# A change to a kernel

A Trainium2 kernel in Tile for eight cores. Each change is traced through the code before it is run; then its result is given, and at the end why.

## The inputs

From the reference program:

~~~python
D_MODEL = 1024
BATCH = 1
SEQ = 2048
DEPTH = 1
GRID_W = 64
CTX_LEN = 256
N_HEADS_A = 8
HEAD_DIM_A = 128
WIDTH_A = N_HEADS_A * HEAD_DIM_A
QKV_CONV = 3
CHUNK = 64
WIDTH_B = 1024
N_GROUPS_B = 8
CONV_B = 3
N_DIR = 2
SPLIT_SIZES = (3 * WIDTH_A, WIDTH_A, 2 * N_DIR * N_HEADS_A, WIDTH_B, WIDTH_B, WIDTH_B, WIDTH_B, D_MODEL, D_MODEL)
IN_COLS = sum(SPLIT_SIZES)
DN_ALPHA = (2.0 * DEPTH) ** 0.25
DN_BETA = (8.0 * DEPTH) ** -0.25
LN_EPS = 1e-5
RMS_EPS = 1e-6
L2_EPS = 1e-6
kernel_name = "hybrid_gdn_shortconv_dit_block"
_first_inputs = setup_float32
~~~

The reference program's inputs, by name, type and shape, before any split over the cores:

~~~text
x: bfloat16 [1, 2048, 1024]
c: bfloat16 [1, 1024]
ctx: bfloat16 [1, 256, 1024]
c_ctx: bfloat16 [1024]
w_mod: bfloat16 [1, 1024, 3072]
b_mod: bfloat16 [1, 3072]
w_in: bfloat16 [1, 1024, 10272]
b_in: bfloat16 [1, 10272]
conv_qkv_w: bfloat16 [1, 3, 3072]
a_log: bfloat16 [1, 2, 8]
dt_bias: bfloat16 [1, 2, 8]
o_norm_w: bfloat16 [1, 128]
conv_b_w: bfloat16 [1, 3, 1024]
conv_b_b: bfloat16 [1, 1024]
w_a: bfloat16 [1, 1024, 1024]
w_b: bfloat16 [1, 1024, 1024]
w_out: bfloat16 [1, 1024, 1024]
ln_g: bfloat16 [1, 1024]
ln_b: bfloat16 [1, 1024]
~~~

## The kernel

This version passes the check below.

~~~python
import math
import concourse.bass as bass
import concourse.tile as tile
from concourse import mybir
BF = mybir.dt.bfloat16
F32 = mybir.dt.float32
ACTF = mybir.ActivationFunctionType
ALU = mybir.AluOpType
GROUP = [list(range(8))]
LN_EPS = 1e-5
RMS_EPS = 1e-6
L2_EPS = 1e-6
ALPHA = 2.0 ** 0.25
def input_shard_spec():
    return {"w_mod": (None, None, ("core_a", "core_b", "hbm"))}
def kernel(tc, ins, outs):
    nc = tc.nc
    out = outs[0]
    x, c, ctx, c_ctx = ins["x"], ins["c"], ins["ctx"], ins["c_ctx"]
    w_mod, b_mod, w_in, b_in = ins["w_mod"], ins["b_mod"], ins["w_in"], ins["b_in"]
    conv_qkv_w, a_log, dt_bias = ins["conv_qkv_w"], ins["a_log"], ins["dt_bias"]
    o_norm_w, conv_b_w, conv_b_b = ins["o_norm_w"], ins["conv_b_w"], ins["conv_b_b"]
    w_a, w_b, w_out, ln_g, ln_b = ins["w_a"], ins["w_b"], ins["w_out"], ins["ln_g"], ins["ln_b"]
    V, A, P, G, SY = nc.vector, nc.scalar, nc.tensor, nc.gpsimd, nc.sync
    pid = nc.partition_id()
    ds = bass.ds
    from contextlib import ExitStack
    NOSYNC = mybir.DependencyInfo(mybir.DependencyClass.NoSync, mybir.DependencyReason.DATA)
    es = ExitStack()
    with es:
        const = es.enter_context(tc.sbuf_pool(name="const", bufs=1))
        big = es.enter_context(tc.sbuf_pool(name="big", bufs=1))
        wst = es.enter_context(tc.sbuf_pool(name="wst", bufs=4))
        tmp = es.enter_context(tc.sbuf_pool(name="tmp", bufs=2))
        psB = es.enter_context(tc.psum_pool(name="psB", bufs=2))
        psG = es.enter_context(tc.psum_pool(name="psG", bufs=2))
        psR = es.enter_context(tc.psum_pool(name="psR", bufs=2))
        psS = es.enter_context(tc.psum_pool(name="psS", bufs=1))
        phases = [[]]
        def next_phase(name):
            i = A.preload_act_table_set(name)
            for q in phases[-1]:
                tc.add_manual_dep(i.ins, q.name, NOSYNC, reason="act table order")
            phases.append([i.ins])
        def ph(i):
            tc.add_manual_dep(i.ins, phases[-1][0].name, NOSYNC, reason="act table order")
            phases[-1].append(i.ins)
            return i
        LNEXP, SILU = "natural_log_exp_and_others", "silu_and_others"
        next_phase(LNEXP)
        esM = ExitStack()
        pm = esM.enter_context(tc.sbuf_pool(name="pm", bufs=1, side="right"))
        esA = ExitStack()
        pa = esA.enter_context(tc.sbuf_pool(name="pa", bufs=1))
        prm0 = const.tile([32, 128], BF, name="prm0")
        prm = const.tile([128, 128], BF, name="prm")
        onesb = const.tile([128, 128], BF, name="onesb")
        ident = const.tile([128, 128], BF, name="ident")
        G.memset(onesb[:], 1.0)
        G.affine_select(ident[:], onesb[:], [[-1, 128]], ALU.is_equal, 0.0, base=0, channel_multiplier=1)
        G.memset(prm[:], 0.0)
        xo = pa.tile([128, 2, 1024], BF, name="xo")
        co = pa.tile([32, 1024], BF, name="co")
        wm = wst.tile([128, 8, 384], BF, name="wm", tag="wB")
        wA = pa.tile([128, 8, 4, 128], BF, name="wA")
        wab32 = const.tile([128, 8, 32], BF, name="wab32")
        al_b = const.tile([128, 2, 8], BF, name="al_b")
        dt_b = const.tile([128, 2, 8], BF, name="dt_b")
        bab_b = const.tile([128, 4, 8], BF, name="bab_b")
        A.dma_start(out=prm0[0:8, :], in_=c[0, :].rearrange("(r f) -> r f", f=128))
        SY.dma_start(out=xo[:, 0], in_=x[0, ds((pid + (pid // 4) * 8) * 128, 128), :])
        A.dma_start(out=prm0[8:16, :], in_=c_ctx[:].rearrange("(r f) -> r f", f=128))
        SY.dma_start(out=co[:], in_=ctx[0, ds(pid * 32, 32), :])
        A.dma_start(out=prm0[16:19, :], in_=b_mod[0, ds(pid * 384, 384)].rearrange("(r f) -> r f", f=128))
        SY.dma_start(out=wm[:], in_=w_mod[0].rearrange("(k p) n -> p k n", p=128))
        SY.dma_start(out=xo[:, 1], in_=x[0, ds((pid + 4) * 128, 128), :])
        G.dma_start(out=prm[33:81, :], in_=b_in[0, 4128:10272].rearrange("(r f) -> r f", f=128))
        G.dma_start(out=prm[19:23, :], in_=b_in[0, 0:4096].rearrange("(s c) -> s c", c=1024)[:, ds(pid * 128, 128)])
        G.dma_start(out=prm[23:32, :], in_=conv_qkv_w[0].rearrange("i (s c) -> (i s) c", c=1024)[:, ds(pid * 128, 128)])
        G.dma_start(out=prm[32:33, :], in_=o_norm_w[:, :])
        G.dma_start(out=prm[81:105, :], in_=conv_b_w[0].rearrange("i (r f) -> (i r) f", f=128))
        G.dma_start(out=prm[105:113, :], in_=conv_b_b[0, :].rearrange("(r f) -> r f", f=128))
        G.dma_start(out=al_b[:], in_=a_log[0].flatten().partition_broadcast(128).rearrange("p (d h) -> p d h", h=8))
        G.dma_start(out=dt_b[:], in_=dt_bias[0].flatten().partition_broadcast(128).rearrange("p (d h) -> p d h", h=8))
        G.dma_start(out=bab_b[:], in_=b_in[0, 4096:4128].partition_broadcast(128).rearrange("p (j h) -> p j h", h=8))
        segw = lambda s: w_in[0, :, 4128 + s * 1024:4128 + (s + 1) * 1024]
        def wload(src, h, after=None):
            w = wst.tile([128, 8, 512], BF, name="wB", tag="wB")
            if after is not None:
                V.tensor_copy(w[0:1, 0, 0:1], after)
            SY.dma_start(out=w[:], in_=src[:, h * 512:h * 512 + 512].rearrange("(k p) n -> p k n", p=128))
            return w
        SY.dma_start(out=wab32[:], in_=w_in[0, :, 4096:4128].rearrange("(k p) n -> p k n", p=128))
        for s in range(4):
            SY.dma_start(out=wA[:, :, s, :],
                         in_=w_in[0, :, s * 1024:(s + 1) * 1024].rearrange("(k p) n -> p k n", p=128)[:, :, ds(pid * 128, 128)])
        epsln = const.tile([128, 4], F32, name="eps")
        V.memset(epsln[:, 0:1], LN_EPS)
        V.memset(epsln[:, 1:2], L2_EPS)
        V.memset(epsln[:, 2:3], RMS_EPS)
        V.memset(epsln[:, 3:4], -0.5 * math.log(128.0))
        def ln_stats(src, np_, nm):
            st = tmp.tile([128, 2, 6], F32, name="st", tag="st")
            for i in range(2):
                V.bn_stats(st[:np_, i, :], src[:, i * 512:(i + 1) * 512])
            mv = tmp.tile([128, 4], F32, name="mv", tag="mv")
            V.bn_aggr(mv[:np_, 0:2], st[:np_])
            ph(A.activation(mv[:np_, 2:3], mv[:np_, 1:2], ACTF.Ln, bias=epsln[:np_, 0:1]))
            ph(A.activation(mv[:np_, 3:4], mv[:np_, 2:3], ACTF.Exp, scale=-0.5))
            return mv
        nTO = pa.tile([128, 8, 160], BF, name="nTO")
        nTM = pa.tile([128, 8, 128], BF, name="nTM")
        nO = pa.tile([128, 8, 8, 160], BF, name="nO")
        nM = pm.tile([128, 8, 8, 128], BF, name="nM")
        n_sb = pa.tile([128, 3, 1024], BF, name="n_sb")
        def normed(i, src, np_, mv):
            V.tensor_scalar(n_sb[:np_, i, :], src, mv[:np_, 0:1], mv[:np_, 3:4], ALU.subtract, ALU.mult)
            pt = psR.tile([128, 8, 128], BF, name="pt", tag="r")
            for k in range(8):
                P.transpose(pt[:, k, :np_], n_sb[:np_, i, k * 128:(k + 1) * 128], ident[:np_, :np_])
            return pt
        def gather(dst, src, stream):
            with tc.collective(replica_groups=GROUP, shared_outs=[dst[:]], sems=1, stream=stream) as cc:
                (recv,) = cc.sems
                inc = cc.remote_dma_broadcast_einops(dst[:], src[:], remote_sem=recv, repeat="R p k t -> S p R k t")
                cc.wait_inc(recv, inc, acquire=[dst[:]])
        ET = mybir.EngineType
        with tc.manual_schedule(engines={ET.DVE, ET.Activation, ET.PE}):
            mvO = ln_stats(xo[:, 0, :], 128, 0)
            pp = psG.tile([128, 128], BF, name="pp", tag="g")
            P.transpose(pp[:, 0:19], prm0[0:19, :], ident[0:19, 0:19])
            pcm = const.tile([128, 32], F32, name="pcm")
            V.tensor_copy(pcm[:, 0:19], pp[:, 0:19])
            sc_e = const.tile([128, 16], F32, name="sc_e")
            ph(A.activation(sc_e[:], pcm[:, 0:16], ACTF.Exp, scale=-1.0))
            ptO = normed(1, xo[:, 0, :], 128, mvO)
            V.tensor_scalar(sc_e[:], sc_e[:], 1.0, None, ALU.add)
            V.reciprocal(sc_e[:], sc_e[:])
            scb = const.tile([128, 8, 2], BF, name="scb")
            V.tensor_mul(scb[:].rearrange("p k j -> p j k"), sc_e[:].rearrange("p (j k) -> p j k", j=2),
                         pcm[:, 0:16].rearrange("p (j k) -> p j k", j=2))
            mps = psG.tile([128, 3, 2], F32, name="mps", tag="g")
            for j in range(3):
                for k in range(8):
                    P.matmul(mps[:, j, :], wm[:, k, j * 128:(j + 1) * 128], scb[:, k, :], start=(k == 0), stop=(k == 7))
            modT = const.tile([128, 3, 2], F32, name="modT")
            modi = V.tensor_add(modT[:], mps[:], pcm[:, 16:19].unsqueeze(2).to_broadcast([128, 3, 2]))
            mod = const.tile([128, 8, 3, 2], F32, name="mod")
            with tc.collective(replica_groups=GROUP, shared_outs=[mod[:]], sems=1, stream="m") as cc:
                (recv,) = cc.sems
                inc = cc.remote_dma_broadcast_einops(mod[:], modT[:], remote_sem=recv, repeat="R p j c -> S p R j c")
                cc.wait_inc(recv, inc, acquire=[mod[:]])
            modf = mod[:].rearrange("p r j c -> p (r j) c")
            mvC = ln_stats(co[:, :], 32, 1)
            V.tensor_copy(nTO[:, 0:4, 32:160], ptO[:, 0:4])
            A.copy(nTO[:, 4:8, 32:160], ptO[:, 4:8])
            ptC = normed(0, co[:, :], 32, mvC)
            V.tensor_copy(nTO[:, :, 0:32], ptC[:, :, 0:32])
            gather(nO, nTO, "n")
            mvM = ln_stats(xo[:, 1, :], 128, 2)
            ptM = normed(2, xo[:, 1, :], 128, mvM)
            nTi = V.tensor_copy(nTM[:, 0:4], ptM[:, 0:4])
            A.copy(nTM[:, 4:8], ptM[:, 4:8])
            gather(nM, nTM, "n2")
        def lateP(i):
            tc.add_manual_dep(i.ins, nTi.ins.name, NOSYNC, reason="startup order")
            return i
        ones_ms = const.tile([128, 128], BF, name="ones_ms")
        onesf = const.tile([128, 128], F32, name="onesf")
        ut = const.tile([128, 128], F32, name="ut")
        lt = const.tile([128, 128], F32, name="lt")
        sel = const.tile([128, 3, 128], BF, name="sel")
        masks = const.tile([128, 3, 128], BF, name="masks")
        mbd = const.tile([128, 4, 32], BF, name="mbd")
        E16 = const.tile([128, 16, 32], BF, name="E16")
        lateP(G.memset(ones_ms[:], 1.0 / 128))
        lateP(G.memset(onesf[:], 1.0))
        lateP(G.affine_select(ut[:], onesf[:], [[1, 128]], ALU.is_ge, 0.0, base=0, channel_multiplier=-1))
        lateP(G.affine_select(lt[:], onesf[:], [[-1, 128]], ALU.is_ge, 0.0, base=0, channel_multiplier=1))
        for g in range(3):
            lateP(G.affine_select(sel[:, g], onesb[:], [[0, 128]], ALU.is_ge, 0.0, base=-32 * g, channel_multiplier=1))
            lateP(G.affine_select(sel[:, g], sel[:, g], [[0, 128]], ALU.is_ge, 0.0, base=32 * g + 2, channel_multiplier=-1))
        R6 = const.tile([128, 12, 128], BF, name="R6")
        lateP(G.memset(R6[:], 0.0))
        mneg = const.tile([128, 4, 128], BF, name="mneg")
        zb_ = pa.tile([128, 2, 128], BF, name="zb_")
        lateP(G.memset(zb_[:], 0.0))
        lateP(G.affine_select(mneg[:, 0:2], zb_[:], [[0, 2], [1, 128]], ALU.is_ge, -1e30, base=0, channel_multiplier=-1))
        lateP(G.affine_select(mneg[:, 2:4], zb_[:], [[0, 2], [-1, 128]], ALU.is_ge, -1e30, base=0, channel_multiplier=1))
        s8 = pa.tile([128, 16, 8], BF, name="s8")
        s32 = pa.tile([128, 4, 32], BF, name="s32")
        def same(dst, nb, B):
            lateP(G.affine_select(dst[:], onesb[:].rearrange("p (b f) -> p b f", f=B), [[-B, nb], [0, B]], ALU.is_ge, 0.0, base=0, channel_multiplier=1))
            lateP(G.affine_select(dst[:], dst[:], [[B, nb], [0, B]], ALU.is_ge, 0.0, base=B - 1, channel_multiplier=-1))
        same(s8, 16, 8)
        same(s32, 4, 32)
        s8f = s8[:].rearrange("p b f -> p (b f)")
        s32f = s32[:].rearrange("p b f -> p (b f)")
        pp = psG.tile([128, 128], BF, name="pp", tag="g")
        lateP(P.transpose(pp[:], prm[:], ident[:]))
        pc = const.tile([128, 128], F32, name="pc")
        V.tensor_copy(pc[:], pp[:])
        pch = const.tile([128, 80], F32, name="pch")
        V.tensor_scalar(pch[:], pc[:, 33:113], 0.5, None, ALU.mult)
        sc1 = const.tile([128, 8, 2], F32, name="sc1")
        V.tensor_scalar(sc1[:], modf[:, 8:16, :], 1.0, None, ALU.add)
        shb = const.tile([128, 8, 2], BF, name="shb")
        V.tensor_copy(shb[:], modf[:, 0:8, :])
        wab = const.tile([128, 8, 4], BF, name="wab")
        late = lambda i: tc.add_manual_dep(i.ins, modi.ins.name, NOSYNC, reason="startup order")
        late(V.tensor_copy(wab[:].unsqueeze(3), wab32[:].rearrange("p k (j h) -> p k j h", h=8)[:, :, :, ds(pid, 1)]))
        sml = const.tile([128, 8], F32, name="sml")
        late(V.tensor_copy(sml[:, 0:2].unsqueeze(2), al_b[:, :, ds(pid, 1)]))
        late(V.tensor_copy(sml[:, 2:4].unsqueeze(2), dt_b[:, :, ds(pid, 1)]))
        late(V.tensor_copy(sml[:, 4:8].unsqueeze(2), bab_b[:, :, ds(pid, 1)]))
        ph(A.activation(sml[:, 0:2], sml[:, 0:2], ACTF.Exp))
        V.tensor_add(sml[:, 4:6], sml[:, 4:6], sml[:, 2:4])
        def colblocks(src, mov, fn, after=None):
            for h in range(2):
                w = src[h] if isinstance(src, list) else wload(src, h, after)
                for j in range(0, 4, 2):
                    ps = psB.tile([128, 2, 256], F32, name="ps", tag="mm")
                    for jj in range(2):
                        for k in range(8):
                            P.matmul(ps[:, jj], w[:, k, (j + jj) * 128:(j + jj + 1) * 128], mov[:, k, :], start=(k == 0), stop=(k == 7))
                    with tc.high_priority():
                        fn(4 * h + j, ps)
        bia = lambda s, j: pc[:, 33 + s * 8 + j:34 + s * 8 + j]
        biah = lambda s, j: pch[:, s * 8 + j:s * 8 + j + 1]
        zsB = big.tile([128, 8, 256], BF, name="zsB", tag="zsB")
        tg = [big.tile([128, 8, 256], BF, name=f"tg{i}") for i in range(2)]
        wX = pm.tile([128, 8, 4, 128], BF, name="wX")
        wC = pa.tile([128, 8, 3, 128], BF, name="wC")
        wabm = const.tile([128, 2, 8, 4], BF, name="wabm")
        for j in range(2):
            V.tensor_mul(wabm[:, j], wab[:], sc1[:, :, j].unsqueeze(2).to_broadcast([128, 8, 4]))
        for k in range(8):
            V.tensor_scalar(wC[:, k], wA[:, k, 0:3], sc1[:, k, 1:2], None, ALU.mult)
        for k in range(8):
            wxi = V.tensor_scalar(wX[:, k], wA[:, k], sc1[:, k, 0:1], None, ALU.mult)
        bps = psG.tile([128, 4, 2], F32, name="bps", tag="g")
        for s in range(4):
            for k in range(8):
                P.matmul(bps[:, s, :], wA[:, k, s, :], shb[:, k, :], start=(k == 0), stop=(k == 7))
        biasA = const.tile([128, 4, 2], F32, name="biasA")
        V.tensor_add(biasA[:], bps[:], pc[:, 19:23].unsqueeze(2).to_broadcast([128, 4, 2]))
        babp = psG.tile([128, 2, 4], F32, name="babp", tag="g")
        for j in range(2):
            for k in range(8):
                P.matmul(babp[:, j, :], shb[:, k, j:j + 1].to_broadcast([128, 128]), wab[:, k, :], start=(k == 0), stop=(k == 7))
        bab = const.tile([128, 2, 4], F32, name="bab")
        V.tensor_add(bab[:], babp[:], sml[:, 4:8].unsqueeze(1).to_broadcast([128, 2, 4]))
        hB = big.tile([128, 8, 256], BF, name="hB", tag="hB")
        for k in range(8):
            for dst, src in ((hB[:, k, 0:128], nTO[:, k, 32:160]), (hB[:, k, 128:256], nTM[:, k, :])):
                A.activation(dst, src, ACTF.Identity, scale=sc1[:, k, 0:1], bias=modf[:, k, 0:1])
        nC = pa.tile([128, 8, 8, 32], BF, name="nC")
        nci = V.tensor_copy(nC[:], nO[:, :, :, 0:32].rearrange("p r k t -> p k r t"))
        tc.add_manual_dep(nci.ins, wxi.ins.name, NOSYNC, reason="startup order")
        def lateD(i):
            tc.add_manual_dep(i.ins, nci.ins.name, NOSYNC, reason="startup order")
        lateD(V.tensor_sub(masks[:, 0, :], ident[:], s8f))
        lateD(V.tensor_sub(masks[:, 1, :], s8f, s32f))
        lateD(V.tensor_sub(masks[:, 2, :], s32f, onesb[:]))
        lateD(V.tensor_copy(mbd[:], s32[:]))
        e1 = pa.tile([128, 32], F32, name="e1")
        lateD(V.tensor_reduce(e1[:], ident[:].rearrange("p (b f) -> p f b", f=32), mybir.AxisListType.X, ALU.add))
        lateD(V.tensor_copy(E16[:], e1[:].unsqueeze(1).to_broadcast([128, 16, 32])))
        abp = psS.tile([128, 18, 4], F32, name="abp", tag="s0")
        def ab_logits(ch):
            for k in range(8):
                xc = ch - 2
                if ch < 2:
                    l = nC[:, k, 4 * ch:4 * ch + 4].rearrange("p r t -> p (r t)")
                elif 4 <= xc < 12:
                    l = nM[:, xc - 4, k, :]
                else:
                    l = nO[:, xc if xc < 4 else xc - 8, k, 32:160]
                P.matmul(abp[:, ch, :], l, wabm[:, 0 if ch >= 2 else 1, k, :], start=(k == 0), stop=(k == 7))
        for ch in list(range(2, 6)) + list(range(14, 18)) + [0, 1]:
            ab_logits(ch)
        qkv = big.tile([128, 3, 2304], BF, name="qkv")
        zs = big.tile([128, 2048], BF, name="zs")
        cw = lambda s, i: pc[:, 23 + 3 * i + s:24 + 3 * i + s]
        dgw = pm.tile([128, 3, 3, 128], BF, name="dgw")
        for s in range(3):
            lateP(G.tensor_mul(dgw[:, s], ident[:].unsqueeze(1).to_broadcast([128, 3, 128]),
                         pc[:, 23 + s:30 + s:3].unsqueeze(2).to_broadcast([128, 3, 128])))
        ux = [pm.tile([128, 8, 66], BF, name=f"ux{i}") for i in range(6)]
        uc = [pa.tile([128, 258], BF, name=f"uc{i}") for i in range(3)]
        for t in uc:
            lateP(G.memset(t[:, 0:258:257], 0.0))
        for t in ux:
            lateP(G.memset(t[:, :, 0:66:65], 0.0))
        def conv(s, dst, u, n, pool, tag):
            pv = pool.tile([128, 512], F32, name="pv", tag=tag)
            o = pv[:, 0:n] if n == 256 else pv[:].rearrange("p (r t) -> p r t", t=64)
            for i in range(3):
                mv_ = u[:, i:i + n] if n == 256 else u[:, :, i:i + 64]
                P.matmul(o, dgw[:, s, i], mv_, start=(i == 0), stop=(i == 2))
            ph(A.activation(dst, pv[:, 0:n], ACTF.Silu))
        later = []
        sn = [0]
        def stag():
            sn[0] += 1
            return f"s{sn[0] % 2}"
        def proj_ctx():
            for s in range(3):
                ps = psG.tile([128, 512], F32, name="ps", tag="g")
                for k in range(8):
                    P.matmul(ps[:, 0:256].rearrange("p (r t) -> p r t", t=32), wC[:, k, s, :], nC[:, k], start=(k == 0), stop=(k == 7))
                A.activation(uc[s][:, 1:257], ps[:, 0:256], ACTF.Identity, bias=biasA[:, s, 1:2])
                later.append((qkv[:, s, 0:256], s, uc[s], 256))
        uxn = [0]
        def act_add(o, i_, b_):
            A.activation(o, i_, ACTF.Identity, bias=b_)
        def dve_add(o, i_, b_):
            V.tensor_scalar(o, i_, b_, None, ALU.add)
        def proj(src, sl0, off, ch0, pool, tag, addb, direct=False):
            for s in range(4):
                ps = pool.tile([128, 512], F32, name="ps", tag=tag)
                for k in range(8):
                    P.matmul(ps[:].rearrange("p (r t) -> p r t", t=128), wX[:, k, s, :], src[:, sl0:sl0 + 4, k, off:off + 128],
                             start=(k == 0), stop=(k == 7))
                if s == 3:
                    zv = zs[:, ch0 * 128:ch0 * 128 + 512]
                    if direct:
                        ph(A.activation(zv, ps[:], ACTF.Silu, bias=biasA[:, 3, 0:1]))
                        continue
                    with tc.high_priority():
                        addb(zv, ps[:], biasA[:, 3, 0:1])
                    later.append((zv, None, None, 512))
                    continue
                u = ux[uxn[0] % 6]
                uxn[0] += 1
                with tc.high_priority() if not direct else ExitStack():
                    addb(u[:, :, 1:65], ps[:].rearrange("p (r t) -> p r t", t=64), biasA[:, s, 0:1])
                later.append((qkv[:, s, 256 + ch0 * 128:256 + ch0 * 128 + 512], s, u, 512))
                if direct:
                    convs(True)
        def dve_conv(sg, dst, u):
            t0 = tmp.tile([128, 8, 64], BF, name="t0", tag="sq")
            V.tensor_scalar(t0[:], u[:, :, 0:64], cw(sg, 0), None, ALU.mult)
            t1 = tmp.tile([128, 8, 64], BF, name="t1", tag="rn")
            V.scalar_tensor_tensor(t1[:], u[:, :, 1:65], cw(sg, 1), t0[:], ALU.mult, ALU.add)
            dv = dst.rearrange("p (r t) -> p r t", t=64)
            V.scalar_tensor_tensor(dv, u[:, :, 2:66], cw(sg, 2), t1[:], ALU.mult, ALU.add)
            ph(A.activation(dst, dst, ACTF.Silu))
        def convs(dve=False, pool=None):
            for dst, sg, u, n in later:
                if dve:
                    dve_conv(sg, dst, u)
                    continue
                if u is None:
                    ph(A.activation(dst, dst, ACTF.Silu))
                else:
                    conv(sg, dst, u, n, pool or psR, stag() if pool else "r")
            later.clear()
        proj_ctx()
        for ch in range(6, 14):
            ab_logits(ch)
        lg_in = const.tile([128, 2, 9, 4], F32, name="lg_in")
        abv = abp[:].rearrange("p (b t) (k d) -> p d k b t", t=2, d=2)
        bv = bab[:].rearrange("p c (k d) -> p c d k", d=2)
        for d in range(2):
            td = slice(2 * d, 2 * d + 2)
            V.tensor_add(lg_in[:, :, 1:9, td], abv[:, d, :, 8:0:-1, :] if d else abv[:, d, :, 1:9, :],
                         bv[:, 0, d].unsqueeze(2).unsqueeze(3).to_broadcast([128, 2, 8, 2]))
            V.tensor_add(lg_in[:, :, 0, td], abv[:, d, :, 0, :], bv[:, 1, d].unsqueeze(2).to_broadcast([128, 2, 2]))
        V.tensor_scalar(lg_in[:, 1], lg_in[:, 1], -1.0, None, ALU.mult)
        xin = lg_in[:].rearrange("p a b t -> p (a b t)")
        def ct(nm, shape=(128, 72), dt=F32):
            return (const if nm == "sp" else pa).tile(list(shape), dt, name=nm)
        ab_, ee, ss, s2, ac, sp = ct("ab_"), ct("ee"), ct("ss"), ct("s2"), ct("ac"), ct("sp")
        V.scalar_tensor_tensor(ab_[:], xin, -1.0, xin, ALU.mult, ALU.max)
        ph(A.activation(ee[:], ab_[:], ACTF.Exp, scale=-1.0))
        V.tensor_scalar(ss[:], ee[:], 2.0, None, ALU.add)
        V.reciprocal(ss[:], ss[:])
        V.tensor_mul(ss[:], ss[:], ee[:])
        V.tensor_mul(s2[:], ss[:], ss[:])
        V.tensor_scalar(ac[:], s2[:], 1.0 / 13, None, ALU.mult)
        for cf in (1.0 / 11, 1.0 / 9, 1.0 / 7, 1.0 / 5, 1.0 / 3):
            V.scalar_tensor_tensor(ac[:], ac[:], cf, s2[:], ALU.add, ALU.mult)
        V.scalar_tensor_tensor(ac[:], ac[:], 1.0, ss[:], ALU.add, ALU.mult)
        V.tensor_scalar(sp[:], xin, 0.0, None, ALU.max)
        V.scalar_tensor_tensor(sp[:], ac[:], 2.0, sp[:], ALU.mult, ALU.add)
        spv = sp[:].rearrange("p (a b t) -> p a b t", a=2, t=4)
        gg = const.tile([128, 9, 4], F32, name="gg")
        for d in range(2):
            V.tensor_scalar(gg[:, :, 2 * d:2 * d + 2], spv[:, 0, :, 2 * d:2 * d + 2], sml[:, d:d + 1], -1.0, ALU.mult, ALU.mult)
        gcp = psS.tile([128, 2, 9, 4], F32, name="gcp", tag="s1")
        P.matmul(gcp[:, 0, :, 0:2], ut[:], gg[:, :, 0:2], start=True, stop=True)
        P.matmul(gcp[:, 0, :, 2:4], lt[:], gg[:, :, 2:4], start=True, stop=True)
        P.matmul(gcp[:, 1], onesf[:], gg[:], start=True, stop=True)
        gc = const.tile([128, 2, 36], F32, name="gc")
        V.tensor_copy(gc[:], gcp[:].rearrange("p a b t -> p a (b t)"))
        nbj = const.tile([128, 36], F32, name="nbj")
        spb = sp[:, 36:72]
        V.scalar_tensor_tensor(nbj[:], gc[:, 0], -1.0, spb, ALU.mult, ALU.subtract)
        prt = const.tile([128, 3, 3, 12], BF, name="prt")
        res = const.tile([128, 3, 12], F32, name="res")
        lrv = gc[:, 0].rearrange("p (g s) -> p g s", g=3)
        V.tensor_copy(prt[:, :, 0], lrv)
        V.tensor_sub(res[:], lrv, prt[:, :, 0])
        V.tensor_copy(prt[:, :, 1], res[:])
        V.tensor_sub(res[:], res[:], prt[:, :, 1])
        V.tensor_copy(prt[:, :, 2], res[:])
        pt = psS.tile([128, 128], BF, name="ptr", tag="s0")
        P.transpose(pt[:108, :], prt[:].rearrange("p g a s -> p (g a s)"), ident[:])
        rw = const.tile([108, 128], BF, name="rw")
        V.tensor_copy(rw[:], pt[:108, :])
        for g in range(3):
            SY.dma_start(out=R6[32 * g:32 * g + 3], in_=rw[36 * g:36 * g + 36, :])
        next_phase(SILU)
        convs()
        for sl0, ch0 in ((0, 0), (4, 12)):
            proj(nO, sl0, 32, ch0, psG, "g", act_add, True)
        next_phase(LNEXP)
        esA.close()
        gb = es.enter_context(tc.sbuf_pool(name="gb", bufs=1, reuse_waits="tile"))
        gd = es.enter_context(tc.sbuf_pool(name="gd", bufs=2, reuse_waits="tile"))
        def l2norm(c0, n, pool, tag):
            for s in (1, 0):
                sl = qkv[:, s, c0:c0 + n]
                sq = tmp.tile([128, 512], BF, name="sq", tag="sq")
                V.tensor_mul(sq[:, :n], sl, sl)
                ps = pool.tile([128, 512], F32, name="ps", tag=tag or stag())
                P.matmul(ps[:, :n], onesb[:], sq[:, :n], start=True, stop=True)
                lg = tmp.tile([128, 512], F32, name="lg", tag="lg", bufs=1)
                ph(A.activation(lg[:, :n], ps[:, :n], ACTF.Ln, bias=epsln[:, 1:2]))
                rn = tmp.tile([128, 512], BF, name="rn", tag="rn")
                if s == 0:
                    ph(A.activation(rn[:, :n], lg[:, :n], ACTF.Exp, scale=-0.5, bias=epsln[:, 3:4]))
                else:
                    ph(A.activation(rn[:, :n], lg[:, :n], ACTF.Exp, scale=-0.5))
                V.tensor_mul(sl, sl, rn[:, :n])
        for c0, n in ((0, 256), (256, 512), (256 + 1536, 512)):
            l2norm(c0, n, psG, "g")
        ex = const.tile([128, 3, 36], F32, name="ex")
        V.tensor_sub(ex[:, 1], gc[:, 1], gc[:, 0])
        V.tensor_sub(ex[:, 1], ex[:, 1], sp[:, 36:72])
        ph(A.activation(ex[:, 1], ex[:, 1], ACTF.Exp))
        ph(A.activation(ex[:, 0], gc[:, 0], ACTF.Exp))
        ph(A.activation(ex[:, 2], gc[:, 1], ACTF.Exp))
        GP = gb.tile([128, 18, 2, 128], BF, name="GP")
        QT = qkv[:, 0, :].rearrange("p (c t) -> p c t", t=128)
        KT = qkv[:, 1, :].rearrange("p (c t) -> p c t", t=128)
        VT = qkv[:, 2, :].rearrange("p (c t) -> p c t", t=128)
        Kt, Vt = KT, VT
        def chunkset(c0):
            ps = psR.tile([128, 2, 2, 128], F32, name="psg", tag="r")
            for i in range(2):
                P.matmul(ps[:, i], KT[:, c0 + i, :], qkv[:, 0:2, (c0 + i) * 128:(c0 + i + 1) * 128], start=True, stop=True)
            A.copy(GP[:, c0:c0 + 2], ps[:])
            pt = psR.tile([128, 2, 2, 128], BF, name="pt2", tag="r")
            for i in range(2):
                P.transpose(pt[:, 0, i, :], KT[:, c0 + i, :], ident[:])
                P.transpose(pt[:, 1, i, :], VT[:, c0 + i, :], ident[:])
            A.copy(qkv[:, 1:3, c0 * 128:(c0 + 2) * 128], pt[:].rearrange("p a i t -> p a (i t)"))
        done = set()
        def need(cs):
            for c0 in cs:
                if c0 not in done:
                    done.add(c0)
                    chunkset(c0)
        OTO = gb.tile([128, 8, 128], BF, name="OTO")
        OTM = gb.tile([128, 8, 128], BF, name="OTM")
        def oslot(ch):
            xc = ch - 2
            if 4 <= xc < 12:
                return OTM[:, xc - 4]
            return OTO[:, xc if xc < 4 else xc - 8]
        seen = set()
        Sf = [None, None]
        Sb = [None, None]
        def chunk_of(b, t):
            if b == 0:
                return t % 2
            return 2 * b + t if t < 2 else 18 - 2 * b + (t - 2)
        SBS = [[0, 1, 2], [3, 4, 5, 6], [7, 8]]
        def pidx(nb, bi, t):
            return (t // 2) * 2 * nb + bi * 2 + t % 2
        def cut(ap, stride, off, dstep, count, n):
            return bass.AP(ap.tensor, ap.offset + off, [list(ap.ap[0]), [dstep - off, 2], [stride, count], [1, n]])
        def lowcut(ap, stride, off, dstep, count, n):
            return bass.AP(ap.tensor, ap.offset, [list(ap.ap[0]), [dstep + off, 2], [stride, count], [1, n]])
        def prep(sb):
            D = {}
            q = sb % 2
            gq = g2 if q else gb
            for bi, b in enumerate(SBS[sb]):
                s0 = 4 * b
                cf, cb = chunk_of(b, 0), chunk_of(b, 2)
                need([cf, cb])
                rows = R6[:, 4 * (b % 3):4 * (b % 3) + 4, :]
                ps = psR.tile([128, 4, 128], F32, name="dif", tag="r")
                if b > 0:
                    P.matmul(ps[:], sel[:, b // 3], rows, start=True, stop=True)
                    EG = gd.tile([128, 4, 128], BF, name="EG", tag="EG")
                    ph(A.activation(EG[:], ps[:], ACTF.Exp))
                    ps = psR.tile([128, 4, 128], F32, name="dif", tag="r")
                P.matmul(ps[:], sel[:, b // 3], rows, start=True, stop=False)
                P.matmul(ps[:], ident[:], mneg[:], start=False, stop=True)
                DB = gd.tile([128, 4, 128], BF, name="DB", tag="DB")
                for t in range(4):
                    ph(A.activation(DB[:, t], ps[:, t], ACTF.Exp, bias=nbj[:, s0 + t:s0 + t + 1]))
                NT = gd.tile([128, 4, 128], BF, name="NT", tag="NT")
                PD = gq.tile([128, 4, 128], BF, name="PD", tag=f"PD{bi}{q}")
                QG = gq.tile([128, 4, 128], BF, name="QG", tag=f"QG{bi}{q}")
                hs = [(slice(0, 2), cf), (slice(2, 4), cb)]
                for h, c0 in hs:
                    V.tensor_mul(NT[:, h], GP[:, c0:c0 + 2, 1], DB[:, h])
                nm = gq.tile([128, 3, 4, 128], BF, name="nm", tag=f"nm{bi}{q}")
                V.tensor_mul(nm[:, 0], NT[:], masks[:, 0, :].unsqueeze(1).to_broadcast([128, 4, 128]))
                for m in (1, 2):
                    G.tensor_mul(nm[:, m], NT[:], masks[:, m, :].unsqueeze(1).to_broadcast([128, 4, 128]))
                if b > 0:
                    for h, c0 in hs:
                        V.tensor_mul(PD[:, h], GP[:, c0:c0 + 2, 0], DB[:, h])
                        V.tensor_mul(QG[:, h], QT[:, c0:c0 + 2], EG[:, h])
                D[bi] = (nm, PD, QG, nm[:, 0], nm[:, 1])
            return D
        D = prep(0)
        fill = tc.high_priority(offset=-200000)
        fill.__enter__()
        proj(nM, 0, 0, 4, psB, "mm", dve_add)
        proj(nM, 4, 0, 8, psB, "mm", dve_add)
        xin_ = big.tile([128, 8, 256], BF, name="xin_", tag="e1")
        def f_x(j, ps):
            for jj in range(2):
                act_add(xin_[:, j + jj], ps[:, jj], bia(0, j + jj))
        colblocks(segw(0), hB, f_x, nTM[0:1, 0, 0:1])
        fill.__exit__(None, None, None)
        next_phase(SILU)
        convs(pool=psS)
        next_phase(LNEXP)
        for c0 in (256 + 512, 256 + 1024):
            l2norm(c0, 512, psS, None)
        fill = tc.high_priority(offset=-200000)
        fill.__enter__()
        ub = big.tile([128, 8, 4, 66], BF, name="ub", tag="e2")
        lateP(G.memset(ub[:, :, :, 0:66:65], 0.0))
        cz = big.tile([128, 8, 256], BF, name="cz", tag="cz")
        def f_c(j, ps):
            for jj in range(2):
                q = j + jj
                V.scalar_tensor_tensor(ub[:, q, :, 1:65], ps[:, jj].rearrange("p (r t) -> p r t", t=64), bia(2, q),
                                       xin_[:, q].rearrange("p (r t) -> p r t", t=64), ALU.add, ALU.mult)
            p2 = psB.tile([128, 2, 256], F32, name="ps", tag="mm")
            for jj in range(2):
                q = j + jj
                dgb = tmp.tile([128, 3, 128], BF, name="dgb", tag="dgb")
                lateP(G.tensor_mul(dgb[:], ident[:].unsqueeze(1).to_broadcast([128, 3, 128]),
                                   pc[:, 81 + q:98 + q:8].unsqueeze(2).to_broadcast([128, 3, 128])))
                for i in range(3):
                    P.matmul(p2[:, jj].rearrange("p (r t) -> p r t", t=64), dgb[:, i], ub[:, q, :, i:i + 64], start=(i == 0), stop=(i == 2))
                act_add(cz[:, q], p2[:, jj], pc[:, 105 + q:106 + q])
        colblocks(segw(2), hB, f_c, nTM[0:1, 0, 0:1])
        yb = cz
        def f_b(j, ps):
            for jj in range(2):
                V.scalar_tensor_tensor(yb[:, j + jj], ps[:, jj], bia(1, j + jj), cz[:, j + jj], ALU.add, ALU.mult)
        colblocks(segw(1), hB, f_b)
        fill.__exit__(None, None, None)
        esM.close()
        esQ = ExitStack()
        g2 = esQ.enter_context(tc.sbuf_pool(name="g2", bufs=1, side="right", reuse_waits="tile"))
        def kstage(sb, D):
            for e in range(2):
                for bi, b in enumerate(SBS[sb]):
                    s0 = 4 * b
                    for h, c0 in ((slice(0, 2), chunk_of(b, 0)), (slice(2, 4), chunk_of(b, 2))):
                        G.tensor_mul(D[bi][3 + e][:, h], Kt[:, c0:c0 + 2],
                                     ex[:, e, s0 + h.start:s0 + h.stop].unsqueeze(2).to_broadcast([128, 2, 128]))
        def xstage(sb, D):
            nb = len(SBS[sb])
            ns = 4 * nb
            def packed_mm(m, rhs, lhs=None):
                ps = psR.tile([128, ns, 32], F32, name="pk", tag="r")
                for bi in range(nb):
                    for t in range(4):
                        i = pidx(nb, bi, t)
                        P.matmul(ps[:, i, :], D[bi][0][:, m, t, :] if lhs is None else lhs[:, i].rearrange("p a b -> p (a b)"),
                                 rhs[:, i, :], start=True, stop=True)
                return ps
            X = gb.tile([128, ns, 32], BF, name="X", tag="X")
            for it in range(7):
                ps = packed_mm(0, X if it else E16[:, 0:ns])
                if it == 0:
                    V.tensor_add(X[:], ps[:], E16[:, 0:ns])
                else:
                    n = 7 - it
                    a_ = [lowcut(z, 8, 8 - n, 64 * nb, 8 * nb, n) for z in (X[:], ps[:], E16[:])]
                    V.tensor_add(a_[0], a_[1], a_[2])
            XT = gb.tile([128, ns, 32], BF, name="XT", tag="XT")
            V.transpose(XT[:], X[:])
            ps = packed_mm(1, X)
            N2 = gb.tile([128, ns, 32], BF, name="N2", tag="N2")
            A.copy(N2[:], ps[:])
            def expand(src, nm):
                o = gb.tile([128, ns, 4, 32], BF, name=nm, tag=nm)
                V.tensor_mul(o[:], src[:].unsqueeze(2).to_broadcast([128, ns, 4, 32]),
                             mbd[:].unsqueeze(1).to_broadcast([128, ns, 4, 32]))
                return o
            N2b = expand(N2, "NXb")
            F = gb.tile([128, ns, 32], BF, name="F", tag="F")
            for it in range(3):
                ps = packed_mm(0, F if it else XT, N2b)
                if it == 0:
                    V.tensor_add(F[:], ps[:], XT[:])
                else:
                    n = 24 - 8 * it
                    a_ = [cut(z, 32, 32 - n, 64 * nb, 2 * nb, n) for z in (F[:], ps[:], XT[:])]
                    V.tensor_add(a_[0], a_[1], a_[2])
            X32 = gb.tile([128, ns, 32], BF, name="X32", tag="X32")
            V.transpose(X32[:], F[:])
            X32b = expand(X32, "NXb")
            Fb = expand(F, "Fb")
            kstage(sb, D)
            return X32b, Fb
        def tstage(sb, D, X32b, Fb):
            bs = SBS[sb]
            nb = len(bs)
            X32v = X32b[:].rearrange("p i a b -> p i (a b)")
            Fbv = Fb[:].rearrange("p i a b -> p i (a b)")
            N3s, T3s, UWs, QEs, ATs = [], [], [], [], []
            for bi in range(nb):
                nm = D[bi][0]
                ps = psG.tile([128, 4, 128], F32, name="n3p", tag="g")
                for t in range(4):
                    P.matmul(ps[:, t], nm[:, 2, t, :], X32v[:, pidx(nb, bi, t), :], start=True, stop=True)
                N3 = gb.tile([128, 4, 128], BF, name="N3", tag=f"N3{bi}")
                A.copy(N3[:], ps[:])
                N3s.append(N3)
                T3s.append(gb.tile([128, 4, 128], BF, name="T3", tag=f"T3{bi}"))
            for it in range(3):
                n = 128 if it == 0 else 128 - 32 * (it + 1)
                o = 128 - n
                for bi in range(nb):
                    N3, T3 = N3s[bi], T3s[bi]
                    fb0 = Fbv[:, 2 * bi, :]
                    fsrc = bass.AP(fb0.tensor, fb0.offset + o, [list(fb0.ap[0]), [2 * nb * 128 - o, 2], [128, 2], [1, n]])
                    ps = psG.tile([128, 4, 128], F32, name="f3p", tag="g")
                    for t in range(4):
                        cs = slice(o, 128) if t < 2 else slice(0, n)
                        P.matmul(ps[:, t, cs], N3[:, t, :], T3[:, t, cs] if it else Fbv[:, pidx(nb, bi, t), :], start=True, stop=True)
                    V.tensor_add(cut(T3[:], 128, o, 256, 2, n), cut(ps[:], 128, o, 256, 2, n), fsrc)
            for bi in range(nb):
                b, T3, KG = bs[bi], T3s[bi], D[bi][3]
                UW = gb.tile([128, 2, 4, 128], BF, name="UW", tag=f"UW{bi}")
                UWs.append(UW)
                psu = psG.tile([128, 4, 128], F32, name="psw", tag="g")
                for t in range(4):
                    P.matmul(psu[:, t], T3[:, t, :], KG[:, t, :], start=True, stop=True)
                A.copy(UW[:, 1], psu[:])
                psu = psG.tile([128, 4, 128], F32, name="psu", tag="g")
                for t in range(4):
                    P.matmul(psu[:, t], T3[:, t, :], Vt[:, chunk_of(b, t), :], start=True, stop=True)
                A.copy(UW[:, 0], psu[:])
            for bi in range(nb):
                b, UW = bs[bi], UWs[bi]
                nm, PD, QG, KG, KD = D[bi]
                AT = gb.tile([128, 4, 128], BF, name="AT", tag=f"T3{bi}")
                QE = gb.tile([128, 4, 128], BF, name="QE", tag=f"N3{bi}")
                psu = psG.tile([128, 4, 128], F32, name="psk", tag="g")
                for t in range(4) if b else (1, 2):
                    P.matmul(psu[:, t], UW[:, 1, t, :], KD[:, t, :], start=True, stop=True)
                ts_ = slice(0, 4) if b else slice(1, 3)
                A.mul(AT[:, ts_], psu[:, ts_], -1.0)
                if b > 0:
                    psu = psG.tile([128, 4, 128], F32, name="psq", tag="g")
                    for t in range(4):
                        P.matmul(psu[:, t], UW[:, 1, t, :], PD[:, t, :], start=True, stop=True)
                    V.tensor_sub(QE[:], QG[:], psu[:])
                for stp in range(2):
                    for d in range(2):
                        scan(b, stp, d, UW, PD, QE, KD, AT)
        def scan(b, stp, d, UW, PD, QE, KD, AT):
            t = stp if d == 0 else 3 - stp
            ch = chunk_of(b, t)
            s0 = 4 * b
            last = b == 8 and stp == 1
            SC = psS.tile([128, 2, 128], F32, name="SC", tag=f"s{d}")
            S0, F0 = Sb[d], Sf[d]
            first = S0 is None
            if not last:
                pst = SC[:, 0]
                P.matmul(pst, KD[:, t, :], UW[:, 0, t, :], start=True, stop=first)
                if not first:
                    P.matmul(pst, AT[:, t, :], S0[:], start=False, stop=True)
            if b > 0:
                po = SC[:, 1]
                P.matmul(po, UW[:, 0, t, :], PD[:, t, :], start=True, stop=False)
                P.matmul(po, S0[:], QE[:, t, :], start=False, stop=True)
            if not last:
                Sb[d] = gd.tile([128, 128], BF, name="Sb", tag=f"Sb{d}")
                Sf[d] = gd.tile([128, 128], F32, name="Sf", tag=f"Sf{d}")
                for dst in (Sb[d], Sf[d]):
                    if first:
                        V.tensor_copy(dst[:], pst)
                    else:
                        V.scalar_tensor_tensor(dst[:], F0[:], ex[:, 2, s0 + t:s0 + t + 1], pst, ALU.mult, ALU.add)
            if b > 0:
                o = oslot(ch)
                if ch in seen:
                    V.tensor_add(o, o, po)
                else:
                    seen.add(ch)
                    A.copy(o, po)
        mg = big.tile([128, 2, 8, 128], BF, name="mg", tag="e1")
        def tail(pc_i, OT, za, zb):
            OTf = OT[:].rearrange("p c t -> p (c t)")
            for b, z0 in ((0, za), (1, zb)):
                sl = OTf[:, b * 512:b * 512 + 512]
                sq = tmp.tile([128, 512], BF, name="sq", tag="sq")
                ph(A.square(sq[:], sl))
                ps = psR.tile([128, 512], F32, name="ps", tag="r")
                P.matmul(ps[:], ones_ms[:], sq[:], start=True, stop=True)
                lg = tmp.tile([128, 512], F32, name="lg", tag="lg", bufs=1)
                ph(A.activation(lg[:], ps[:], ACTF.Ln, bias=epsln[:, 2:3]))
                rn = tmp.tile([128, 512], BF, name="rn", tag="rn")
                ph(A.activation(rn[:], lg[:], ACTF.Exp, scale=-0.5))
                t1 = tmp.tile([128, 512], BF, name="yt", tag="ma")
                V.scalar_tensor_tensor(t1[:], sl, pc[:, 32:33], rn[:], ALU.mult, ALU.mult)
                V.tensor_mul(sl, t1[:], zs[:, z0 * 128:z0 * 128 + 512])
            yp = ya[:, pc_i]
            with tc.collective(replica_groups=GROUP, shared_outs=[yp], sems=1, stream=f"y{pc_i}") as cc:
                (recv,) = cc.sems
                inc = cc.remote_dma_broadcast_einops(yp, OT[:], remote_sem=recv, rearrange="R p S t -> S p R t")
                cc.wait_inc(recv, inc, acquire=[yp])
            tk = slice(128 * pc_i, 128 * pc_i + 128)
            for h in range(2):
                ps = psB.tile([128, 4, 128], F32, name="ps", tag="mm")
                for j in range(4):
                    for k in range(8):
                        P.matmul(ps[:, j], wa[h][:, k, j * 128:(j + 1) * 128], yp[:, k, :], start=(k == 0), stop=(k == 7))
                hs = slice(4 * h, 4 * h + 4)
                t0 = tmp.tile([128, 4, 128], BF, name="ma", tag="ma")
                V.scalar_tensor_tensor(t0[:], tg[0][:, hs, tk], 1.0, ps[:], ALU.add, ALU.mult)
                V.tensor_add(mg[:, pc_i, hs], t0[:], mb[:, hs, tk])
            r1 = big.tile([128, 1024], F32, name="r1", tag="hB")
            for hf in range(2):
                ps = psB.tile([128, 512], F32, name="ps", tag="mm")
                for k in range(8):
                    P.matmul(ps[:], mg[:, pc_i, k, :], wo[hf][:, k, :], start=(k == 0), stop=(k == 7))
                hs = slice(hf * 512, hf * 512 + 512)
                V.tensor_mul(r1[:, hs], ps[:], gate[:, hs])
                V.scalar_tensor_tensor(r1[:, hs], xr[:, pc_i, hs], ALPHA, r1[:, hs], ALU.mult, ALU.add)
            mv = ln_stats(r1[:], 128, pc_i)
            o = os_[:, pc_i]
            V.tensor_scalar(o, r1[:], mv[:, 0:1], mv[:, 3:4], ALU.subtract, ALU.mult)
            V.tensor_mul(o, o, lngb[:, 0])
            V.tensor_add(o, o, lngb[:, 1])
            if pc_i == 1:
                with tc.collective(replica_groups=GROUP, shared_outs=[oM[:]], sems=1, stream="oM") as cc:
                    (recv,) = cc.sems
                    inc = cc.remote_dma_broadcast_einops(oM[:], o, remote_sem=recv, repeat="R p c -> S p R c")
                    cc.wait_inc(recv, inc, acquire=[oM[:]])
                for g in range(2):
                    SY.dma_start(out=out[0, 512 + 512 * g:1024 + 512 * g, :].rearrange("(r p) c -> p r c", p=128),
                                 in_=oM[:, 4 * g:4 * g + 4])
        def branch_gates():
            def f_z(j, ps):
                for jj in range(2):
                    ph(A.activation(zsB[:, j + jj], ps[:, jj], ACTF.Silu, bias=bia(3, j + jj)))
            colblocks(segw(3), hB, f_z)
            for i in range(2):
                def f_g(j, ps, i=i):
                    for jj in range(2):
                        ph(A.activation(tg[i][:, j + jj], ps[:, jj], ACTF.Tanh, bias=biah(4 + i, j + jj), scale=0.5))
                colblocks(segw(4 + i), hB, f_g)
            V.tensor_mul(yb[:], yb[:], zsB[:])
            mb = big.tile([128, 8, 256], BF, name="mb", tag="e2")
            def f_wb(j, ps):
                V.scalar_tensor_tensor(mb[:, j:j + 2], tg[1][:, j:j + 2], 1.0, ps[:], ALU.add, ALU.mult)
            colblocks(w_b[0], yb, f_wb)
            gate = big.tile([128, 1024], F32, name="gate", tag="cz")
            gh = const.tile([128, 2, 8], BF, name="gh")
            gf = const.tile([128, 8], F32, name="gf")
            V.tensor_scalar(gf[:], modf[:, 16:24, 0], 0.5, None, ALU.mult)
            V.tensor_copy(gh[:, 0], gf[:])
            V.tensor_sub(gh[:, 1], gf[:], gh[:, 0])
            for hf in range(2):
                ps = psB.tile([128, 4, 128], F32, name="ps", tag="mm")
                for i in range(2):
                    dg = tmp.tile([128, 4, 128], BF, name="dg", tag="ma")
                    lateP(G.tensor_mul(dg[:], ident[:].unsqueeze(1).to_broadcast([128, 4, 128]),
                                       gh[:, i, 4 * hf:4 * hf + 4].unsqueeze(2).to_broadcast([128, 4, 128])))
                    P.matmul(ps[:], onesb[:], dg[:], start=(i == 0), stop=(i == 1))
                A.copy(gate[:, hf * 512:hf * 512 + 512], ps[:].rearrange("p a b -> p (a b)"))
            lngb = big.tile([128, 2, 1024], BF, name="lngb", tag="zsB")
            SY.dma_start(out=lngb[:, 0], in_=ln_g[0, :].partition_broadcast(128))
            SY.dma_start(out=lngb[:, 1], in_=ln_b[0, :].partition_broadcast(128))
            wa = [wload(w_a[0], h) for h in range(2)]
            wo = [wload(w_out[0], h) for h in range(2)]
            return mb, gate, lngb, wa, wo
        XF = xstage(0, D)
        D1 = prep(1)
        tstage(0, D, *XF)
        XF = xstage(1, D1)
        D = prep(2)
        tstage(1, D1, *XF)
        esQ.close()
        g3 = es.enter_context(tc.sbuf_pool(name="g3", bufs=1, side="right", reuse_waits="tile"))
        ya = g3.tile([128, 2, 8, 128], BF, name="ya")
        os_ = g3.tile([128, 2, 1024], BF, name="os_")
        oM = g3.tile([128, 8, 1024], BF, name="oM")
        xr = g3.tile([128, 2, 1024], BF, name="xr")
        SY.dma_start(out=xr[:, 0], in_=x[0, ds((pid + (pid // 4) * 8) * 128, 128), :])
        SY.dma_start(out=xr[:, 1], in_=x[0, ds((pid + 4) * 128, 128), :])
        XF = xstage(2, D)
        next_phase(SILU)
        fill = tc.high_priority(offset=-200000)
        fill.__enter__()
        mb, gate, lngb, wa, wo = branch_gates()
        fill.__exit__(None, None, None)
        next_phase(LNEXP)
        with tc.high_priority(offset=-100000):
            tail(1, OTM, 4, 8)
        tstage(2, D, *XF)
        tail(0, OTO, 0, 12)
        oall = [wst.tile([128, 8, 512], BF, name=f"oall{h}", tag="wB") for h in range(2)]
        for h in range(2):
            with tc.collective(replica_groups=GROUP, shared_outs=[oall[h][:]], sems=1, stream=f"o{h}") as cc:
                (recv,) = cc.sems
                inc = cc.remote_dma_broadcast_einops(oall[h][:], os_[:, 0, h * 512:h * 512 + 512], remote_sem=recv, repeat="R p c -> S p R c")
                cc.wait_inc(recv, inc, acquire=[oall[h][:]])
            for g in range(2):
                (SY if g else A).dma_start(
                    out=out[0, 1536 * g:1536 * g + 512, h * 512:h * 512 + 512].rearrange("(r p) c -> p r c", p=128),
                    in_=oall[h][:, 4 * g:4 * g + 4])
~~~

## The check

Each version is built for the chip and then run in the instruction-level simulator with its race detector on. The run must end, and the outputs must be finite and agree with the reference within bounds. A version can fail by a data race, a semaphore race, a deadlock, NaN or inf, wrong values, a read of memory that it has not written, or a refusal by the build. The simulator fills memory that was never written with NaN and refuses most reads of bytes that still belong to an earlier tile. Tile gives a tile its slot at its first write; tiles of one tag take their slots in the order in which the code first writes them, while other ready work may be reordered; a deadlock over slots is found when the kernel is built.

## Change 1, to the kernel above

~~~diff
--- before.py
+++ after.py
@@ -736,7 +736,7 @@
                         P.matmul(ps[:, j], wa[h][:, k, j * 128:(j + 1) * 128], yp[:, k, :], start=(k == 0), stop=(k == 7))
                 hs = slice(4 * h, 4 * h + 4)
                 t0 = tmp.tile([128, 4, 128], BF, name="ma", tag="ma")
-                V.scalar_tensor_tensor(t0[:], tg[0][:, hs, tk], 1.0, ps[:], ALU.add, ALU.mult)
+                V.tensor_mul(t0[:], tg[0][:, hs, tk], ps[:])
                 V.tensor_add(mg[:, pc_i, hs], t0[:], mb[:, hs, tk])
             r1 = big.tile([128, 1024], F32, name="r1", tag="hB")
             for hf in range(2):
@@ -760,24 +760,33 @@
                     SY.dma_start(out=out[0, 512 + 512 * g:1024 + 512 * g, :].rearrange("(r p) c -> p r c", p=128),
                                  in_=oM[:, 4 * g:4 * g + 4])
         def branch_gates():
+            nb3 = const.tile([128, 3, 8], F32, name="nb3")
+            for i in range(3):
+                V.tensor_scalar(nb3[:, i], pc[:, 33 + 8 * (3 + i):41 + 8 * (3 + i)], -1.0, None, ALU.mult)
+            def sigm(dst, ps, i, j):
+                e = tmp.tile([128, 2, 256], F32, name="sge", tag="sge", bufs=1)
+                for jj in range(2):
+                    ph(A.activation(e[:, jj], ps[:, jj], ACTF.Exp, scale=-1.0, bias=nb3[:, i, j + jj:j + jj + 1]))
+                ph(A.activation(e[:], e[:], ACTF.Ln, bias=1.0))
+                ph(A.activation(dst, e[:], ACTF.Exp, scale=-1.0))
             def f_z(j, ps):
                 for jj in range(2):
-                    ph(A.activation(zsB[:, j + jj], ps[:, jj], ACTF.Silu, bias=bia(3, j + jj)))
+                    V.scalar_tensor_tensor(yb[:, j + jj], ps[:, jj], bia(3, j + jj), yb[:, j + jj], ALU.add, ALU.mult)
+                sigm(zsB[:, j:j + 2], ps, 0, j)
+                V.tensor_mul(yb[:, j:j + 2], yb[:, j:j + 2], zsB[:, j:j + 2])
             colblocks(segw(3), hB, f_z)
             for i in range(2):
                 def f_g(j, ps, i=i):
-                    for jj in range(2):
-                        ph(A.activation(tg[i][:, j + jj], ps[:, jj], ACTF.Tanh, bias=biah(4 + i, j + jj), scale=0.5))
+                    sigm(tg[i][:, j:j + 2], ps, 1 + i, j)
                 colblocks(segw(4 + i), hB, f_g)
-            V.tensor_mul(yb[:], yb[:], zsB[:])
             mb = big.tile([128, 8, 256], BF, name="mb", tag="e2")
             def f_wb(j, ps):
-                V.scalar_tensor_tensor(mb[:, j:j + 2], tg[1][:, j:j + 2], 1.0, ps[:], ALU.add, ALU.mult)
+                V.tensor_mul(mb[:, j:j + 2], tg[1][:, j:j + 2], ps[:])
             colblocks(w_b[0], yb, f_wb)
             gate = big.tile([128, 1024], F32, name="gate", tag="cz")
             gh = const.tile([128, 2, 8], BF, name="gh")
             gf = const.tile([128, 8], F32, name="gf")
-            V.tensor_scalar(gf[:], modf[:, 16:24, 0], 0.5, None, ALU.mult)
+            V.tensor_copy(gf[:], modf[:, 16:24, 0])
             V.tensor_copy(gh[:, 0], gf[:])
             V.tensor_sub(gh[:, 1], gf[:], gh[:, 0])
             for hf in range(2):
@@ -808,13 +817,12 @@
         xr = g3.tile([128, 2, 1024], BF, name="xr")
         SY.dma_start(out=xr[:, 0], in_=x[0, ds((pid + (pid // 4) * 8) * 128, 128), :])
         SY.dma_start(out=xr[:, 1], in_=x[0, ds((pid + 4) * 128, 128), :])
-        XF = xstage(2, D)
-        next_phase(SILU)
+        with tc.high_priority():
+            XF = xstage(2, D)
         fill = tc.high_priority(offset=-200000)
         fill.__enter__()
         mb, gate, lngb, wa, wo = branch_gates()
         fill.__exit__(None, None, None)
-        next_phase(LNEXP)
         with tc.high_priority(offset=-100000):
             tail(1, OTM, 4, 8)
         tstage(2, D, *XF)
~~~

### Trace

1. The diff, in its order.
- `tail`: `t0` becomes `tg[0] * ps`; same tiles, PSUM tag "mm", tmp tag "ma".
- `branch_gates`: new `nb3` (const, [128,3,8] F32) from `pc`; new `sigm`, with `e` in tmp tag "sge", bufs=1, [128,2,256] F32.
- `f_z`: V updates `yb` from `ps`, `sigm` fills `zsB`, V multiplies into `yb`. The later full multiply is gone.
- `f_g`: `sigm` writes `tg[i]` in place of Tanh. `f_wb` drops the +1. `gf` loses the 0.5.
- Bottom: `xstage(2, D)` gets high priority; `next_phase(SILU)` and the following `next_phase(LNEXP)` go.

2. Is the algebra whole? Old `tg` was tanh(y/2), so `(tg + 1)` was 2·sigmoid(y). Both terms of `mg` carried the 2, and `gf` carried 0.5. Now `tg` is sigmoid(y), both terms carry 1 and `gf` carries 1. The three sites `t0`, `f_wb` and `gf` all changed together, and no other line reads `tg`. The scale matches.

3. The sigmoid: e = exp(-ps - b), then ln(e + 1), then exp(-ln(1 + e)) = 1/(1+e). For y = 0: e = 1, ln 2 = 0.693, result 0.5. For y = -20: e = 4.9e8, ln = 20, result 2e-9. For y = 20: e = 2e-9, 1+e rounds to 1, result 1. An overflow to inf would need y below about -88, which a projection of normalised activations gives no cause for. Exp's budget of 400 ULP is far under bf16 rounding.

4. Bias columns. `pc` rows 33..80 hold `b_in` from 4128 in rows of 128, eight per segment. `nb3[:, 0]` takes 57:65, segment 3, as `bia(3, .)`. i=1 takes 65:73 and i=2 takes 73:81, as `biah(4)` and `biah(5)`. The last slice ends at 81, where the conv_b weights begin. `sigm(..., 1 + i, j)` for i = 0, 1 picks rows 1 and 2. For j=6, jj=1 the column is 7, in range. `nb3` is fully written in its loop before the first `sigm`.

5. Silu: `yb` gets (z + b)·yb, then times sigmoid(z + b). The old form was yb·silu(z + b); equal. `yb` is `cz`, first filled by `f_c` and multiplied in `f_b`, both traced earlier. With h = 0,1 and j = 0,2 the calls have j = 0,2,4,6, and each covers j and j+1, so all eight blocks are done once. In-place reads and writes name the same elements, and `yb` is bf16 with two inputs, so the offset-overlap hazard of a two-port mode does not arise.

6. Does a PSUM bank collide? `ps` is 2·256·4 = 2048 bytes, one bank. V reads `ps[:, jj]` and ACT reads the same bank in `sigm`. The Trainium skill, "PSUM — Partial Sum Buffer", states that even read against read of two engines on one bank and quadrant collides. Tile's bank tracker serialises any same-bank pair of two engines within a tensor, and `ps` is one tensor. That closes it. The next "mm" tile takes the slot only after both engines release it.

7. Operands: `scalar_tensor_tensor` has one PSUM tensor, an SBUF [128,1] pointer and an SBUF tensor. `V.tensor_mul(mb[:, j:j + 2], tg..., ps[:])` has [128,2,256] on all three; `t0` has [128,4,128] on all three. Each has only one PSUM tensor. `e[:]` matches `dst` in shape. `bias=1.0` is an immediate, which "ScalarE: Activation LUTs" of the Trainium skill allows.

8. Tables. Are Exp and Ln run under the right set? The last remaining load before `branch_gates` is `next_phase(LNEXP)` ahead of the l2norm for 768 and 1280. It is tied behind every Silu of its predecessor phase. All later calls are Exp, Ln, square, copy, mul and Identity. `natural_log_exp_and_others` has exp and ln. Silu and Tanh no longer occur after it, so removing two loads leaves no function without its set. New `ph` calls hang on that load alone, an edge pointing backwards; no cycle.

9. Slots. "sge", one slot: the first Exp takes it, the last Exp of `sigm` reads it, then it frees; the next `sigm` waits on nothing later than that. Trips: 4 for z, 8 for the gates. "zsB": written by `sigm`, last read by the `yb` multiply, then `lngb`. "cz": `gate` waits for `yb`'s last matmul in `w_b`. "e2": `mb` waits for `ub`, whose readers are finished earlier. "hB": `r1` waits for the segment 5 matmuls. "wB" has the same sequence: 12 loads, then `oall`. No reverse edge appears.

10. Could the raised `xstage(2)` deadlock with `tstage(1)`? Its N2b wants "NXb", still held by X32b of set 1 until the `n3p` matmuls have read it. Those matmuls use psG and `gb` tags N3, T3. The xstage chain holds psR and X, XT, N2. `tstage` asks for none of these, so it proceeds and frees NXb and Fb. The psR order is xstage(2), then `tail(1)`, then `tail(0)`, and xstage(2) depends on neither. Priority alters choice among ready work, not the dependencies. `kstage` writes `nm` of set 2 after the packed matmuls that read it, tracked.

11. Space at its peak, with gb, gd and pm live (padded to 32): const 14496, big 46720, wst 32768, tmp 9920 + 2048 = 11968, gb 58368, gd 9216, pm 33216. The sum is 206752. Against about 208 KiB there remain about 6,100 bytes. With pa in place of gb and gd: about 199200. With g3 (28672) in place of pm it is smaller. It fits.

12. `pch` is now written and never read; its bytes are initialised and no reader depends on it. `yb` rounding once more in bf16 costs a fraction of a percent at most on one branch.

13. Weighing: no fault was found. The riskiest new access is the two-engine read of `ps` in `f_z`, closed by the same-bank serialisation within one tensor. Remaining doubt lies in the builder's acceptance of the 1.0 bias and in scheduling. The forecast is that the version passes.

Verdict before the run: it passes the check (chance of passing: 86 in 100).

### Result

The version passed the check.

## Why change 1 passed

A near version was refused by the build:

~~~text
AssertionError: In a pool, same tags must have the same bufs, align_bytes and offset, but bufs 2 != 1 or align_bytes 32 != 32 or offset None != None for lg
~~~

From that version to this one:

~~~diff
--- before.py
+++ after.py
@@ -765,5 +765,5 @@
                 V.tensor_scalar(nb3[:, i], pc[:, 33 + 8 * (3 + i):41 + 8 * (3 + i)], -1.0, None, ALU.mult)
             def sigm(dst, ps, i, j):
-                e = tmp.tile([128, 2, 256], F32, name="sge", tag="lg")
+                e = tmp.tile([128, 2, 256], F32, name="sge", tag="sge", bufs=1)
                 for jj in range(2):
                     ph(A.activation(e[:, jj], ps[:, jj], ACTF.Exp, scale=-1.0, bias=nb3[:, i, j + jj:j + jj + 1]))
~~~

The easiest place for this to break was the scratch tile of `sigm`. The passing version allocates it as `e = tmp.tile([128, 2, 256], F32, name="sge", tag="sge", bufs=1)`. The near version wrote `tag="lg"` and gave no bufs, so the tile took the 2 of pool `tmp`. The pool's other `lg` tiles, in `l2norm` and `tail`, carry `tag="lg", bufs=1`. The build stopped with `bufs 2 != 1 ... for lg`. The deciding rule comes from that message: within one pool, tiles of one tag must agree in bufs, align_bytes and offset. Equal size does not help: both tiles are 2048 bytes per partition. A tag of its own meets the rule, at the price of one 2048-byte slot.

The arithmetic also holds. `tg` changes from tanh(y/2) to sigmoid(y), so `t0` and `f_wb` drop the added 1.0 and `gf` drops the 0.5 together. `zsB` now holds sigmoid(z), and `V.scalar_tensor_tensor(yb[:, j + jj], ps[:, jj], bia(3, j + jj), yb[:, j + jj], ALU.add, ALU.mult)` supplies the factor z. After the last remaining `next_phase(LNEXP)`, no Silu or Tanh is left, and the Trainium skill, "ScalarE: Activation LUTs", puts exp and ln in that set.

The trace in hindsight. The forecast was right. Steps 2, 5 and 8 decided it: the factors of two, the Silu split and the single table set. Step 4 misnames an axis: 33..80 are rows of `prm` and, after the transpose, columns of `pc`, and its slices are taken as columns. The totals of step 11 recount: gb 58368, pm 33216 and a peak of 206752, leaving about 6,100 bytes of about 208 KiB. Step 9 used the "sge" slot without comparing its tag and bufs with the other `tmp` tiles, the one rule on which the near version failed. Step 12's "a fraction of a percent" is an estimate; that particular error was not measured. The pass settles the doubts of step 13 over the 1.0 bias in this build and the schedule in the simulator. A chip run is not run.

To carry over. When a change adds a tile under an existing tag of a pool, compare its effective bufs, including the pool default, with every other tile of that tag. When tanh is replaced by sigmoid, check that every added 1.0 and every 0.5 changes with it.
